# A change to a kernel

A Trainium2 kernel in raw Bass for eight cores. Each change is traced through the code before it is run; then its result is given, and at the end why.

## The inputs

From the reference program:

~~~python
D_MODEL = 1024
BATCH = 4
SEQ = 4096
DEPTH = 1
D_PLE = 256
D_MIX = 2 * D_MODEL
D_SSM = D_MIX // 2
D_CONF = D_MIX - D_SSM
SSM_HEAD_DIM = 64
SSM_HEADS = D_SSM // SSM_HEAD_DIM
SSM_GROUPS = 2
SSM_HPG = SSM_HEADS // SSM_GROUPS
SSM_STATE = 128
SSM_CONV_K = 4
CHUNK = 128
CONF_K = 31
LN_EPS = 1e-5
RMS_EPS = 1e-5
COLS = (D_SSM,
        D_SSM,
        SSM_GROUPS * SSM_STATE,
        SSM_GROUPS * SSM_STATE,
        SSM_HEADS,
        2 * D_CONF,
        D_CONF)
D_IN_PROJ = sum(COLS)
SPLITS = tuple(int(s) for s in np.cumsum(COLS)[:-1])
DEEPNORM_ALPHA = (2.0 * DEPTH) ** 0.25
DEEPNORM_BETA = (8.0 * DEPTH) ** -0.25
def setup_inputs(seed: int = 0) -> dict:
    key = jax.random.key(seed)
    ks = jax.random.split(key, 26)
    nrm = jax.random.normal
    f32 = jnp.float32
    x = nrm(ks[0], (BATCH, SEQ, D_MODEL), f32)
    p = nrm(ks[1], (DEPTH, BATCH, SEQ, D_PLE), f32)
    ln_emb_g = 1.0 + 0.02 * nrm(ks[2], (D_MODEL,), f32)
    ln_emb_b = 0.02 * nrm(ks[3], (D_MODEL,), f32)
    w_in = nrm(ks[4], (DEPTH, D_MODEL, D_IN_PROJ), f32) * D_MODEL ** -0.5
    d_xbc = D_SSM + 2 * SSM_GROUPS * SSM_STATE
    ssm_conv_w = nrm(ks[5], (DEPTH, SSM_CONV_K, d_xbc), f32) * SSM_CONV_K ** -0.5
    ssm_conv_b = 0.02 * nrm(ks[6], (DEPTH, d_xbc), f32)
    dt0 = jnp.exp(jax.random.uniform(ks[7], (DEPTH, SSM_HEADS), f32, np.log(1e-3), np.log(1e-1)))
    dt_bias = dt0 + jnp.log(-jnp.expm1(-dt0))
    a_log = jnp.log(jax.random.uniform(ks[8], (DEPTH, SSM_HEADS), f32, 1.0, 16.0))
    d_skip = 1.0 + 0.1 * nrm(ks[9], (DEPTH, SSM_HEADS), f32)
    ssm_norm_g = 1.0 + 0.02 * nrm(ks[10], (DEPTH, D_SSM), f32)
    b_glu = 0.02 * nrm(ks[11], (DEPTH, 2 * D_CONF), f32)
    conf_conv_w = nrm(ks[12], (DEPTH, CONF_K, D_CONF), f32) * CONF_K ** -0.5
    conf_conv_b = 0.02 * nrm(ks[13], (DEPTH, D_CONF), f32)
    conf_ln_g = 1.0 + 0.02 * nrm(ks[14], (DEPTH, D_CONF), f32)
    conf_ln_b = 0.02 * nrm(ks[15], (DEPTH, D_CONF), f32)
    w_out = nrm(ks[16], (DEPTH, D_MIX, D_MODEL), f32) * (DEEPNORM_BETA * (2.0 / (D_MIX + D_MODEL)) ** 0.5)
    b_out = 0.02 * nrm(ks[17], (DEPTH, D_MODEL), f32)
    ln1_g = 1.0 + 0.02 * nrm(ks[18], (DEPTH, D_MODEL), f32)
    ln1_b = 0.02 * nrm(ks[19], (DEPTH, D_MODEL), f32)
    w_ple_gate = nrm(ks[20], (DEPTH, D_MODEL, D_MODEL), f32) * D_MODEL ** -0.5
    w_ple_proj = nrm(ks[21], (DEPTH, D_PLE, D_MODEL), f32) * (DEEPNORM_BETA * (2.0 / (D_PLE + D_MODEL)) ** 0.5)
    ln2_g = 1.0 + 0.02 * nrm(ks[22], (DEPTH, D_MODEL), f32)
    ln2_b = 0.02 * nrm(ks[23], (DEPTH, D_MODEL), f32)
    return {"x": x, "p": p, "ln_emb_g": ln_emb_g, "ln_emb_b": ln_emb_b, "w_in": w_in,
            "ssm_conv_w": ssm_conv_w, "ssm_conv_b": ssm_conv_b, "dt_bias": dt_bias,
            "a_log": a_log, "d_skip": d_skip, "ssm_norm_g": ssm_norm_g, "b_glu": b_glu,
            "conf_conv_w": conf_conv_w, "conf_conv_b": conf_conv_b, "conf_ln_g": conf_ln_g,
            "conf_ln_b": conf_ln_b, "w_out": w_out, "b_out": b_out, "ln1_g": ln1_g,
            "ln1_b": ln1_b, "w_ple_gate": w_ple_gate, "w_ple_proj": w_ple_proj,
            "ln2_g": ln2_g, "ln2_b": ln2_b}
~~~

## The kernel

This version passes the check below. Parts that the changes do not touch are left out, as marked.

~~~python
import numpy as np
from contextlib import ExitStack
import concourse.bass as bass
import concourse.mybir as mybir
from concourse.bass_utils import run_bass_kernel_spmd
F32 = mybir.dt.float32
BF16 = mybir.dt.bfloat16
I32 = mybir.dt.int32
AF = mybir.ActivationFunctionType
ALU = mybir.AluOpType
D_MODEL = 1024
SEQ = 4096
# ... lines 13 to 33 left out
def seed_rsqrt(e, ve, y, n):
    return e.tensor_scalar(out=y[:, 0:n].bitcast(I32), in0=ve[:, 0:n].bitcast(I32), scalar1=-0.5, scalar2=MAGIC, op0=ALU.mult,
                           op1=ALU.add)
def newton(e, tk, ve, y, tb, n):
    for it in range(2):
# ... lines 39 to 42 left out
        tk.mark(e.tensor_scalar(out=tb[:, 0:n], in0=tb[:, 0:n], scalar1=-0.5, scalar2=1.5, op0=ALU.mult, op1=ALU.add))
# ... lines 44 to 49 left out
def newton_stt(e, tk, ve, y, tb, n):
    for it in range(2):
# ... lines 52 to 55 left out
        last = e.scalar_tensor_tensor(out=y[:, 0:n], in0=tb[:, 0:n], scalar=1.5, in1=y[:, 0:n], op0=ALU.add, op1=ALU.mult)
# ... lines 57 to 79 left out
def phase_ssd(nc, g):
# ... lines 81 to 112 left out
    S = sb(nc, st, "S", [128, 1024], F32)
# ... lines 114 to 135 left out
    def N(name):
        return newsem(nc, sems, "A_" + name)
    const_ld, xin_ld = N("const_ld"), [N(f"xin_ld{j}") for j in range(6)]
    wx_ld, wb_ld, wc_ld, wdt_ld, wz_ld = [N(f"wx_ld{j}") for j in range(4)], N("wb_ld"), N("wc_ld"), N("wdt_ld"), N("wz_ld")
    ident, konst, dg4, dDk, rk, abc_ok, dh_ok = N("ident"), N("konst"), N("dg4"), N("dDk"), N("rk"), N("abc_ok"), N("dh_ok")
    st_ok, rs_ok, xn_ok, lnT, hT_ok, hal_cp = N("st_ok"), N("rs_ok"), N("xn_ok"), N("lnT"), N("hT_ok"), N("hal_cp")
    pj, raw_ok, conv, xc_ok, zd, gz_ok = N("pj"), N("raw_ok"), N("conv"), N("xc_ok"), N("zd"), N("gz_ok")
    dtr, v_ok, e_ok, adt_ok, cum, exi_ok, ex_ok = N("dtr"), N("v_ok"), N("e_ok"), N("adt_ok"), N("cum"), N("exi_ok"), N("ex_ok")
    dec_ok, wpre_ok, chl, chl_ok = N("dec_ok"), N("wpre_ok"), N("chl"), N("chl_ok")
    t3_ok, t3_st, L_ld, R_ld = N("t3_ok"), N("t3_st"), N("L_ld"), [N("R_ld0"), N("R_ld1")]
    xT, bT, xdt_ok, xdd_ok, btm_ok, cbm_ok = N("xT"), N("bT"), N("xdt_ok"), N("xdd_ok"), N("btm_ok"), N("cbm_ok")
    seg, lq_ok, mt_ok, yoff, yo_ev, yd, yt_ok = N("seg"), N("lq_ok"), N("mt_ok"), N("yoff"), N("yo_ev"), N("yd"), N("yt_ok")
    snew, sdec, sadd, sbf_ok = N("snew"), N("sdec"), N("sadd"), N("sbf_ok")
    ytg, ss_ok, rms_ok, yn_ok, ynT, ys_ok, ys_st = N("ytg"), N("ss_ok"), N("rms_ok"), N("yn_ok"), N("ynT"), N("ys_ok"), [N("ys_st0"), N("ys_st1")]
    yn_last = N("yn_last")
    gb, ga, hb, sg_ok, s1_ok, u_ok, u_st = N("gb"), N("ga"), N("hb"), N("sg_ok"), N("s1_ok"), N("u_ok"), [N("u_st0"), N("u_st1")]
    sgh_ok, uh_ok, uh_st = N("sgh_ok"), N("uh_ok"), [N("uh_st0"), N("uh_st1")]
    tkd, tkp, tka = Tick(N("dve_chain")), Tick(N("pool_chain")), Tick(N("act_chain"))
# ... lines 154 to 246 left out
    def pool(e):
# ... lines 248 to 257 left out
        e.tensor_copy(out=g.identb[:, :], in_=g.identf[:, :]).then_inc(ident, 1)
# ... lines 259 to 312 left out
        e.tensor_scalar(out=NEGM[:, :, :], in0=U[:, :].unsqueeze(1).to_broadcast([128, 4, 128]), scalar1=30000.0, scalar2=-30000.0,
                        op0=ALU.mult, op1=ALU.add).then_inc(rk, 1)
# ... lines 315 to 330 left out
        for s in range(5, 9):
            if s == 5:
# ... lines 333 to 336 left out
                tkp.mark(e.tensor_tensor(out=d32, in0=g.identf[:, 0:32], in1=g.identf[:, 32:64], op=ALU.add))
                tkp.wait(e)
                tkp.mark(e.tensor_tensor(out=d32, in0=d32, in1=g.identf[:, 64:96], op=ALU.add))
                tkp.wait(e)
                tkp.mark(e.tensor_tensor(out=d32, in0=d32, in1=g.identf[:, 96:128], op=ALU.add))
# ... lines 342 to 346 left out
            for h in range(2):
# ... lines 348 to 385 left out
                tkp.mark(e.tensor_scalar(out=rve[:, :], in0=ss[pr % 2][:, :], scalar1=1.0 / 512.0, scalar2=RMS_EPS,
                                         op0=ALU.mult, op1=ALU.add))
# ... lines 388 to 403 left out
    def dve(e):
# ... lines 405 to 414 left out
        def hT_evac(r):
# ... lines 416 to 423 left out
            for k in range(8):
                ins = e.tensor_scalar(out=g.hT[:, q % 4, k, (r % 2) * 256:(r % 2) * 256 + 256].rearrange("p (a t) -> p a t", a=2),
                                      in0=src[:, :, k, :], scalar1=g.g0fm[:, k:k + 1], scalar2=g.b0fm[:, k:k + 1],
                                      op0=ALU.mult, op1=ALU.add)
            ins.then_inc(hT_ok, 1)
        def raw_ev(n):
# ... lines 430 to 438 left out
            elif m < 10 or q > 4:
# ... lines 440 to 449 left out
        def soft_a(src, n, c0):
            k = n // 16
            tkd.wait(e)
            tkd.mark(e.tensor_tensor(out=v3(v_[:, 0:n], k), in0=v3(src, k), in1=dtb[:, :].unsqueeze(1).to_broadcast([128, k, 16]),
                                     op=ALU.add))
# ... lines 455 to 458 left out
        def soft_b1(n):
# ... lines 460 to 467 left out
            tkd.mark(e.tensor_scalar(out=p_[:, 0:n], in0=w_[:, 0:n], scalar1=1.0 / 11.0, scalar2=1.0 / 9.0,
                                     op0=ALU.mult, op1=ALU.add))
# ... lines 470 to 478 left out
        def soft_b4(dst, n):
# ... lines 480 to 484 left out
            tkd.mark(e.scalar_tensor_tensor(out=dst[:, 0:n], in0=p_[:, 0:n], scalar=2.0, in1=v_[:, 0:n], op0=ALU.mult,
                                            op1=ALU.add))
# ... lines 487 to 516 left out
        def xdd_pre(c):
# ... lines 518 to 520 left out
            e.tensor_tensor(out=v3(xdd[c % 2][:, :]), in0=v3(g.psb(2)[:, :]), in1=bc(wpre[:, c * 16:(c + 1) * 16], 64),
                            op=ALU.mult).then_inc(xdd_ok, 1)
        def xdt_ev(c):
# ... lines 524 to 529 left out
            e.tensor_tensor(out=v3(xdt[c % 2][:, :]), in0=v3(g.psb(2)[:, :]),
                            in1=bc(dtq[q % 2][:, (c % 4) * 16:(c % 4) * 16 + 16], 64), op=ALU.mult).then_inc(xdt_ok, 1)
        def bcb_ev(c):
# ... lines 533 to 537 left out
            tkd.mark(e.tensor_copy(out=B_tm[c % 2][:, :], in_=g.psb(3)[:, 0:256]))
# ... lines 539 to 563 left out
        def yd_add(c):
            mi = c - 16
            for gg in range(2):
# ... lines 567 to 569 left out
                e.tensor_tensor(out=yt[c % 2][:, sl], in0=yt[c % 2][:, sl], in1=g.PS[6 + gg][:, :],
                                op=ALU.add).then_inc(yt_ok, 1)
        def s_add(c):
            mi = c - 16
            e.wait_ge(sdec, mi + 1)
            for gg in range(2):
                e.wait_ge(snew, 32 + 2 * mi + gg + 1)
                sl = slice(gg * 512, (gg + 1) * 512)
                e.tensor_tensor(out=S[:, sl], in0=S[:, sl], in1=g.PS[4 + gg][:, :], op=ALU.add).then_inc(sadd, 1)
        def glu(i):
# ... lines 580 to 589 left out
            e.scalar_tensor_tensor(out=u_fm[i % 2], in0=g.PS[1][:, :].rearrange("p (t f) -> p f t", f=4), scalar=g.bga[:, i:i + 1],
                                   in1=sgA.rearrange("p (t f) -> p f t", f=4), op0=ALU.add, op1=ALU.mult).then_inc(u_ok, 1)
        def halo_glu(i):
# ... lines 593 to 597 left out
            tkd.mark(e.scalar_tensor_tensor(out=sgh, in0=g.PS[3][:, 416:448], scalar=g.bga[:, i:i + 1], in1=sgh, op0=ALU.add,
# ... lines 599 to 615 left out
        for n in range(NB):
# ... lines 617 to 633 left out
            if n == 17:
# ... lines 635 to 637 left out
                for d in (1, 2, 4, 8):
                    tkd.wait(e)
                    ins = e.tensor_tensor(out=p_[:, 0:256 - 16 * d], in0=p_[:, 0:256 - 16 * d], in1=p_[:, 16 * d:256], op=ALU.add)
# ... lines 641 to 733 left out
        tkd.mark(e.tensor_scalar(out=rve[:, :], in0=ss[1][:, :], scalar1=1.0 / 512.0, scalar2=RMS_EPS, op0=ALU.mult, op1=ALU.add))
# ... lines 735 to 746 left out
    def act(e):
# ... lines 748 to 784 left out
        def btm(c):
# ... lines 786 to 788 left out
            e.activation(out=B_tm[c % 2][:, :], in_=g.psb(3)[:, 0:256], func=AF.Copy).then_inc(btm_ok, 1)
# ... lines 790 to 798 left out
        def sbf(mi):
# ... lines 800 to 802 left out
            e.activation(out=Sbf[:, :], in_=S[:, :], func=AF.Copy).then_inc(sbf_ok, 1)
# ... lines 804 to 814 left out
        def ys_ev(c):
# ... lines 816 to 819 left out
            e.activation(out=ysT[c % 2][:, :, :], in_=g.psb(2)[:, :].rearrange("p (a b) -> p a b", a=8),
                         func=AF.Copy).then_inc(ys_ok, 1)
# ... lines 822 to 929 left out
        for gg in range(2):
            ins = e.activation(out=yn[0][:, gg * 512:(gg + 1) * 512], in_=yt[0][:, gg * 512:(gg + 1) * 512], func=AF.Copy,
# ... lines 932 to 936 left out
    def pe(e):
        cnt = {"z": 0}
        def ln_T(r):
# ... lines 940 to 942 left out
            for a in range(2):
                for k in range(8):
                    ins = e.transpose(out=g.psb(4 + a)[:, k * 128:(k + 1) * 128], in_=xn[r % 2][:, a, k * 128:(k + 1) * 128],
                                      identity=g.identb[:, :])
# ... lines 947 to 999 left out
        def x_T(c):
            q, j = c // 4, c % 4
            for ct in range(8):
                ins = e.transpose(out=g.psb(2)[:, ct * 128:(ct + 1) * 128], in_=XC(q)[:, ct, j * 128:(j + 1) * 128],
                                  identity=g.identb[:, :])
            ins.then_inc(xT, 1)
        def b_T(c):
            q, j = c // 4, c % 4
            for b in range(2):
                ins = e.transpose(out=g.psb(3)[:, b * 128:(b + 1) * 128], in_=XC(q)[:, 8 + b, j * 128:(j + 1) * 128],
                                  identity=g.identb[:, :])
# ... lines 1011 to 1036 left out
        def segm(c, qq):
# ... lines 1038 to 1049 left out
            e.matmul(g.PS[4 + n % 2][:, :], lhsT=g.identb[:, :], rhs=NEGM[:, :, :].rearrange("p a b -> p (a b)"), start=True,
# ... lines 1051 to 1092 left out
        def yn_T(c):
# ... lines 1094 to 1101 left out
            for ct in range(8):
                ins = e.transpose(out=g.psb(2)[:, ct * 128:(ct + 1) * 128], in_=yn[c % 2][:, ct * 128:(ct + 1) * 128],
                                  identity=g.identb[:, :])
# ... lines 1105 to 1224 left out
                    if h == 0:
                        dt_raw(s)
                    else:
                        cums(s)
                segm(c1, 2)
                segm(c1, 3)
                if c0 >= 18:
                    yn_T(c0 - 1)
                if P:
                    convo(b)
                y_off(c0)
                if P:
                    z_unit(s, *zo[0])
                    convo(b + 1)
                y_diag(c0)
                if P:
                    z_unit(s, *zo[1])
                    convo(b + 2)
                if s == 8:
                    glu(3 * h + 1)
                if c0 < 31:
                    s_new(c0)
                if s == 8:
                    glu(3 * h + 2)
                if P:
                    proj(b + 3)
                    cnt["raw"] = b + 4
                    z_unit(s, *zo[2])
                    convo(b + 3)
                y_off(c1)
                if P:
                    proj(b + 4)
                    cnt["raw"] = b + 5
                y_diag(c1)
                if P:
                    convo(b + 4)
                    z_unit(s, *zo[3])
                if c1 < 31:
                    s_new(c1)
                if P:
                    proj(b + 5)
                    cnt["raw"] = b + 6
                    convo(b + 5)
        glu(6)
        glu(7)
        yn_T(30)
        yn_T(31)
    with nc.Block() as block:
        block.sync(sp)
        block.gpsimd(pool)
        block.vector(dve)
        block.scalar(act)
        block.tensor(pe)
    end_phase(nc, sems)
    st.close()
def phase_conf(nc, g):
    st = ExitStack()
    sems = []
    Wb, Wa = g.W1, g.W2
    Wcg = sb(nc, st, "Wcg", [128, 8, 1024], BF16)
    W31 = sb(nc, st, "W31", [128, 32, 8, 32, 4], BF16)
    W0 = sb(nc, st, "W0", [128, 32, 32, 2], BF16)
    ut = g.ut
    cvo = sb(nc, st, "cvo", [128, 4, 1024], F32)
    nn = [sb(nc, st, f"nn{j}", [128, 1024], F32) for j in range(2)]
    u_fm = [sb(nc, st, f"u_fm{j}", [128, 4, 128], BF16) for j in range(2)]
    sg = g.xq[:, :, :].rearrange("p a b -> p (a b)")[:, 4352:5376].bitcast(F32)
    gy = [sb(nc, st, f"gy{j}", [128, 1024], BF16) for j in range(2)]
    CB, CG, CL = (sb(nc, st, n, [128, 1024], F32) for n in ("CB", "CG", "CL"))
    bga, bgb = g.bga, g.bgb
    bst = [sb(nc, st, f"bstB{j}", [128, 2, 6], F32) for j in range(4)]
    mv = sb(nc, st, "mvB", [128, 4, 2], F32)
    ve, tb = sb(nc, st, "veB", [128, 4], F32), sb(nc, st, "tbB", [128, 4], F32)
    lr, ln = sb(nc, st, "lrB", [128, 4], F32), sb(nc, st, "lnB", [128, 4], F32)
    def N(name):
        return newsem(nc, sems, "B_" + name)
    cb_ld, bc_ld = N("cb_ld"), N("bc_ld")
    wg_ld = [N(f"wg_ld{j}") for j in range(2)]
    w31_d = N("w31_d")
    gb, ga, sg_ok, u_ok, u_st = N("gb"), N("ga"), N("sg_ok"), N("u_ok"), [N("u_st0"), N("u_st1")]
# ... lines 1305 to 1310 stand in the diff
    def sp(e):
        def store_u(qq, i):
            P = 8 * (qq - 1) + i
            e.wait_ge(u_ok, P + 1)
            e.dma_start(out=g.U_d[:, i * 128:(i + 1) * 128, 8 + 128 * qq:136 + 128 * qq].rearrange("f c t -> c f t"),
                        in_=u_fm[P % 2][:, :, :]).then_inc(u_st[P % 2], 16)
        def load_u(qq, h):
            for j in range(2):
                e.wait_ge(u_st[j], 16 * (4 * (qq - 1) + 2 * h + 2))
            e.wait_ge(cv, 8 * (qq - 1) + 4 * h + 4)
            for f in range(4):
                e.dma_start(out=ut[f * 32:(f + 1) * 32, 16 * h:16 * h + 16, :],
                            in_=g.U_d[f, h * 512:(h + 1) * 512, 128 * qq:128 * qq + 136].rearrange("(b c) t -> c b t", c=32)
                            ).then_inc(ut_ld[h], 16)
        e.dma_start(out=CB[:, :], in_=g.cbbc_d[:, :]).then_inc(cb_ld, 16)
        for q in range(3):
            for i in range(4):
                store_u(q + 1, i)
                if q == 0 and i == 0:
                    for t_, d_ in ((CG, g.cgbc_d), (CL, g.clbc_d)):
                        e.dma_start(out=t_[:, :], in_=d_[:, :]).then_inc(bc_ld, 16)
            load_u(q + 1, 0)
            for i in range(4, 8):
                store_u(q + 1, i)
            load_u(q + 1, 1)
    def w31_part(e, blk):
        e.tensor_tensor(out=W31[:, blk, :, :, :],
                        in0=g.taps[:, blk, 4:36].rearrange("p (j s) -> p j s", s=4).unsqueeze(2).to_broadcast([128, 8, 32, 4]),
                        in1=g.d32x[:, :, :].unsqueeze(1).to_broadcast([128, 8, 32, 4]), op=ALU.mult).then_inc(w31_d, 1)
    def pool(e):
        e.wait_ge(cv, 1)
        for j in range(2):
            e.dma_start(out=Wcg[:, :, j * 512:(j + 1) * 512],
                        in_=g.w_in[:, 4624 + j * 512:5136 + j * 512].rearrange("(k p) n -> p k n", p=128)).then_inc(wg_ld[j], 16)
        e.wait_ge(bc_ld, 32)
        def beta(n):
            x = nn[n % 2]
            e.wait_ge(ng_ok, n + 1)
            e.tensor_tensor(out=x[:, :], in0=x[:, :], in1=CL[:, :], op=ALU.add).then_inc(nb_ok, 1)
        for q in range(4):
            if q == 3:
                e.wait_ge(gb, 24)
                e.wait_ge(ga, 24)
# ... lines 1354 to 1367 stand in the diff
            e.wait_ge(sg_ok, P + 1)
            if P > 0:
                e.wait_ge(u_ok, P)
            tkd.mark(e.tensor_scalar_add(out=sg[:, :], in0=g.PS[2 * (P % 2)][:, :], scalar1=1.0))
            tkd.wait(e)
            e.wait_ge(ga, P + 1)
            if P >= 2:
                e.wait_ge(u_st[P % 2], 16 * (P // 2))
            e.scalar_tensor_tensor(out=u_fm[P % 2][:, :, :], in0=g.PS[2 * (P % 2) + 1][:, :].rearrange("p (t f) -> p f t", f=4),
                                   scalar=bga[:, i:i + 1], in1=sg[:, :].rearrange("p (t f) -> p f t", f=4), op0=ALU.add,
                                   op1=ALU.mult).then_inc(u_ok, 1)
        def conv_ev(q, gI):
            G = 8 * q + gI
            e.wait_ge(cv, G + 1)
            if q > 0 and gI == 0:
                e.wait_ge(nr_ok, 4 * q)
            e.tensor_tensor(out=cvo[:, :, gI * 128:(gI + 1) * 128].rearrange("p s (b c) -> p b s c", c=32),
                            in0=g.PS[4 + G % 2][:, :].rearrange("p (b c s) -> p b s c", b=4, s=4),
                            in1=CB[:, gI * 128:(gI + 1) * 128].rearrange("p (b c) -> p b c", c=32).unsqueeze(2).to_broadcast([128, 4, 4, 32]),
                            op=ALU.add).then_inc(cv_ok, 1)
        def half_stats(q, psi, c):
            e.wait_ge(cv_ok, 8 * q + 4 * c + 4)
            if q > 0:
                e.wait_ge(rs_ok, q)
            tkd.mark(e.bn_stats(out=bst[psi][:, c, :], in_=cvo[:, 3 - psi, c * 512:(c + 1) * 512]))
        def conv_stats(q, gI):
            conv_ev(q, gI)
            if gI >= 4:
                half_stats(q, gI - 4, 0)
        def stats(q):
            for psi in range(4):
                half_stats(q, psi, 1)
            tkd.wait(e)
            for psi in range(4):
                tkd.mark(e.bn_aggr(out=mv[:, psi, :], in_=bst[psi][:, :, :]))
            tkd.wait(e)
            if q > 0:
                e.wait_ge(nr_ok, 4 * q)
            tkd.mark(e.tensor_scalar_add(out=ve[:, :], in0=mv[:, :, 1], scalar1=LN_EPS))
            tkd.wait(e)
            tkd.mark(seed_rsqrt(e, ve, lr, 4))
            tkd.wait(e)
            tkd.mark(newton_stt(e, tkd, ve, lr, tb, 4))
            tkd.wait(e)
            e.scalar_tensor_tensor(out=ln[:, :], in0=mv[:, :, 0], scalar=-1.0, in1=lr[:, :], op0=ALU.mult,
                                   op1=ALU.mult).then_inc(rs_ok, 1)
# ... lines 1414 to 1419 stand in the diff
                        in1=g.d32x[:, :, 0:2].unsqueeze(1).to_broadcast([128, 32, 32, 2]), op=ALU.mult).then_inc(w31_d, 1)
        def part(gI):
            for blk in range(4 * gI, 4 * gI + 4):
                w31_part(e, blk)
        part(0)
        for i in range(4):
            glu(1, i)
            for gI in (2 * i, 2 * i + 1):
                if gI < 7:
                    part(gI + 1)
                if gI == 0:
                    e.wait_ge(cb_ld, 16)
                conv_stats(0, gI)
        for q in range(4):
            if q > 0:
                for i in range(4):
                    conv_stats(q, 2 * i)
                    if q < 3:
# ... lines 1438 to 1455 stand in the diff
            e.wait_ge(gb, P + 1)
            e.activation(out=g.PS[2 * (P % 2)][:, :], in_=g.PS[2 * (P % 2)][:, :], func=AF.Tanh, bias=bgb[:, i:i + 1],
                         scale=0.5).then_inc(sg_ok, 1)
# ... lines 1459 to 1465 stand in the diff
        def silu_g(n, h):
            e.wait_ge(gt, 2 * n + h + 1)
            if n >= 2 and h == 0:
# ... lines 1469 to 1475 stand in the diff
            e.wait_ge(yT, n + 1)
            e.activation(out=tokens(q, psi), in_=g.psb(7)[:, :].rearrange("p (a b) -> p a b", a=8), func=AF.Copy).then_inc(yc_ok, 1)
        for q in range(4):
            for i in range(4):
                if q < 3:
# ... lines 1481 to 1498 stand in the diff
            if first and P >= 2:
                e.wait_ge(u_ok, P - 1)
            for k in range(8):
                ins = e.matmul(g.PS[bank][:, :], lhsT=W[:, k, i * 128:(i + 1) * 128], rhs=g.hT[:, qq, k, :], start=(k == 0), stop=(k == 7))
            ins.then_inc(sem, 1)
        def glu_b(qq, i):
            half(qq, i, Wb, 2 * (i % 2), True, gb)
        def glu_a(qq, i):
            half(qq, i, Wa, 2 * (i % 2) + 1, False, ga)
        def conv(q, gI):
            G = 8 * q + gI
            if gI % 4 == 0:
                e.wait_ge(ut_ld[gI // 4], 64 * (q + 1))
            if G >= 2:
                e.wait_ge(cv_ok, G - 1)
            if q == 0:
                e.wait_ge(w31_d, 4 * gI + 5)
            for b in range(4):
                blk = 4 * gI + b
                o = b * 128
                for j in range(8, 0, -1):
                    e.matmul(g.PS[4 + G % 2][:, o:o + 128], lhsT=ut[:, blk, j:j + 128],
                             rhs=W31[:, blk, j - 1, :, :].rearrange("p a b -> p (a b)"), start=(j == 8), stop=False)
                ins = e.matmul(g.PS[4 + G % 2][:, o:o + 128].rearrange("p (c s) -> p c s", s=4)[:, :, 2:4], lhsT=ut[:, blk, 0:128],
                               rhs=W0[:, blk, :, :].rearrange("p a b -> p (a b)"), start=False, stop=True)
            ins.then_inc(cv, 1)
        def gate(n, h):
            q, psi = n // 4, n % 4
            if n == 0:
                e.wait_ge(wg_ld[h], 16)
            if 2 * n + h >= 1:
                e.wait_ge(g_ok, 2 * n + h)
            x = tokens(q, psi)
            for k in range(8):
# ... lines 1533 to 1543 stand in the diff
                if q > 0:
                    conv(q, 2 * i)
                if q < 3:
                    glu_b(q + 1, i)
                    glu_a(q + 1, i)
                if q == 0:
                    conv(q, 2 * i)
                if q > 0 and i == 0:
                    y_T(4 * q - 1)
                conv(q, 2 * i + 1)
            for i in range(4):
                n = 4 * q + i
                if q < 3:
                    glu_b(q + 1, 4 + i)
# ... lines 1558 to 1566 stand in the diff
        block.gpsimd(pool)
        block.vector(dve)
        block.scalar(act)
        block.tensor(pe)
    end_phase(nc, sems)
    st.close()
def phase_out(nc, g):
    NP = NCH // 2
    st = ExitStack()
    sems = []
    Wo = [W[:, :, :].rearrange("p a b -> p (a b)").rearrange("p (k n) -> p k n", k=16) for W in (g.W1, g.W2)]
    Wg = [sb(nc, st, f"Wg{j}", [128, 8, 512], BF16) for j in range(2)]
    Wp = sb(nc, st, "Wp", [128, 2, 1024], BF16)
    G0, G1, B1, G2, B2 = (sb(nc, st, n, [128, 1024], F32) for n in ("G0", "G1", "B1", "G2", "B2"))
    B0rows = sb(nc, st, "B0rows", [33, 1024], BF16)
    ngfm = sb(nc, st, "ngfm", [128, 8], F32)
    pT = sb(nc, st, "pT", [128, 2, NM], BF16)
    ys = [sb(nc, st, f"ys{j}", [128, 8, 256], BF16) for j in range(2)]
    xr = [sb(nc, st, f"xr{j}", [128, 1024], F32) for j in range(6)]
    h1 = [sb(nc, st, f"h1{j}", [128, 1024], F32) for j in range(6)]
    h1b = [sb(nc, st, f"h1b{j}", [128, 1024], BF16) for j in range(2)]
    h1T = [sb(nc, st, f"h1T{j}", [128, 8, 128], BF16) for j in range(2)]
    sg = [sb(nc, st, f"sgC{j}", [128, 512], F32) for j in range(2)]
    bst = [sb(nc, st, f"bstC{j}", [128, 2, 6], F32) for j in range(2)]
    def lnset(n):
        return {"mv": [sb(nc, st, f"{n}mv{j}", [128, 2, 2], F32) for j in range(2)],
                "tb": sb(nc, st, n + "tb", [128, 2], F32),
                "nm": sb(nc, st, n + "nm", [128, 2], F32),
                "r": [sb(nc, st, f"{n}r{j}", [128, 2], F32) for j in range(2)],
                "n": [sb(nc, st, f"{n}n{j}", [128, 2], F32) for j in range(2)]}
    l1, l2 = lnset("l1"), lnset("l2")
    f1, f2, hf = h1[0], h1[1], h1[2]
    def N(name):
        return newsem(nc, sems, "C_" + name)
    const_ld, row_ld, g0_ld, x_ld, ys_ld = N("const_ld"), N("row_ld"), N("g0_ld"), [N(f"x_ld{j}") for j in range(6)], [N("ys_ld0"), N("ys_ld1")]
    wo_ld, wg_ld, wp_ld, p_ld = g.wo_ld, [N(f"wg_ld{j}") for j in range(2)], N("wp_ld"), N("p_ld")
    kon_p, kon_d, wsc = N("kon_p"), N("kon_d"), N("wsc")
    t0_ok, g0_ok, op, r_ok = N("t0_ok"), N("g0_ok"), N("op"), N("r_ok")
    rs1, n1_ok, g1_ok, b1_ok, hb_ok, hT, h1_ok = N("rs1"), N("n1_ok"), N("g1_ok"), N("b1_ok"), N("hb_ok"), N("hT"), N("h1_ok")
    gt, pl, sg_ok, ra, rb = N("gt"), N("pl"), N("sg_ok"), N("ra"), N("rb")
    rs2, o_ok, og, ob, out_st = N("rs2"), N("o_ok"), N("og"), N("ob"), [N(f"out_st{j}") for j in range(6)]
    g1_d, b1_d, og_d, ob_d = N("g1_d"), N("b1_d"), N("og_d"), N("ob_d")
    tkd = Tick(N("dve_chain"))
    def sp(e):
        def load_x(m):
            if m >= 6:
                e.wait_ge(n1_ok, m - 5)
            e.dma_start(out=xr[m % 6][:, :], in_=g.xa[NM + m * 128:NM + (m + 1) * 128, :]).then_inc(x_ld[m % 6], 16)
        def load_ys(t):
            if t >= 2:
                e.wait_ge(op, 4 * (t - 1))
            e.dma_start(out=ys[t % 2][:, :, :], in_=g.YS_d[:, :, t * 256:(t + 1) * 256]).then_inc(ys_ld[t % 2], 16)
        def store(m):
            if m < NCH - 1:
                e.wait_ge(ob, m + 1)
            else:
                e.wait_ge(ob_d, 1)
            e.dma_start(out=g.out_d[m * 128:(m + 1) * 128, :], in_=h1[m % 6][:, :]).then_inc(out_st[m % 6], 16)
        for t_, d_ in ((f1[0:33, :], g.b0row_d), (f2[0:33, :], g.boutrow_d), (ngfm[:, :], g.ngfm_d)):
            e.dma_start(out=t_, in_=d_[:, :]).then_inc(row_ld, 16)
        load_ys(0)
        e.dma_start(out=G0[:, :], in_=g.g0bc_d[:, :]).then_inc(g0_ld, 16)
        for m in range(4):
            load_x(m)
        for t_, d_ in ((G1, g.g1bc_d), (B1, g.b1bc_d), (G2, g.g2bc_d), (B2, g.b2bc_d)):
            e.dma_start(out=t_[:, :], in_=d_[:, :]).then_inc(const_ld, 16)
        load_ys(1)
        for t in range(2, NP):
            load_x(2 * t)
            load_x(2 * t + 1)
            load_ys(t)
            if t >= 4:
                store(2 * t - 8)
                store(2 * t - 7)
        for m in range(2 * NP - 8, 2 * NP):
            store(m)
        for j in range(6):
            e.wait_ge(out_st[j], 16 * len(range(j, NCH, 6)))
    def pool(e):
        e.memset(g.ones33[:, :], 1.0).then_inc(kon_p, 1)
# ... lines 1647 to 1658 left out
        def scale_out(m):
# ... lines 1660 to 1663 left out
            e.tensor_tensor(out=o[:, :], in0=o[:, :], in1=B2[:, :], op=ALU.add).then_inc(ob, 1)
        def affine1(m):
# ... lines 1666 to 1669 left out
            e.tensor_tensor(out=x[:, :], in0=x[:, :], in1=B1[:, :], op=ALU.add).then_inc(b1_ok, 1)
# ... lines 1671 to 1685 left out
    def dve(e):
# ... lines 1687 to 1692 left out
        def chain(s, t, normed, done, bank):
# ... lines 1694 to 1702 left out
            for it in range(2):
# ... lines 1704 to 1710 left out
                tkd.mark(e.scalar_tensor_tensor(out=y if it == 0 else yp, in0=tb, scalar=1.5, in1=yp, op0=ALU.add, op1=ALU.mult))
# ... lines 1712 to 1714 left out
        def r_add(m, nb):
# ... lines 1716 to 1718 left out
            e.tensor_tensor(out=xr[m % 6][:, sl], in0=xr[m % 6][:, sl], in1=g.PS[(2 * m + nb) % 3][:, :], op=ALU.add).then_inc(r_ok, 1)
# ... lines 1720 to 1722 left out
        def hT_ev(m):
# ... lines 1724 to 1726 left out
            e.tensor_copy(out=h1T[m % 2][:, :, :], in_=g.psb(3)[:, :].rearrange("p (a b) -> p a b", a=8)).then_inc(h1_ok, 1)
# ... lines 1728 to 1731 left out
        def r2b(m):
            for nb in range(2):
# ... lines 1734 to 1737 left out
                e.scalar_tensor_tensor(out=h1[m % 6][:, sl], in0=h1[m % 6][:, sl], scalar=ALPHA, in1=g.PS[6 + nb][:, :], op0=ALU.mult,
                                       op1=ALU.add).then_inc(rb, 1)
            e.wait_ge(rb, 2 * m + 2)
            stats(h1[m % 6], l2, m)
        def affine(m, count, first, a, b, sem_a, sem_b):
# ... lines 1743 to 1746 left out
            e.tensor_tensor(out=x[:, :], in0=x[:, :], in1=b[:, :], op=ALU.add).then_inc(sem_b, 1)
        e.wait_ge(row_ld, 48)
        e.wait_ge(kon_p, 2)
        tkd.mark(e.scalar_tensor_tensor(out=f1[0:33, :], in0=f1[0:33, :], scalar=ALPHA, in1=f2[0:33, :], op0=ALU.mult, op1=ALU.add))
# ... lines 1751 to 1790 left out
    def act(e):
# ... lines 1792 to 1805 left out
        def hb(m):
            if m < NCH - 2:
                e.wait_ge(b1_ok, m + 1)
            elif m == NCH - 2:
# ... lines 1810 to 1814 left out
            e.activation(out=h1b[m % 2][:, :], in_=h1[m % 6][:, :], func=AF.Copy).then_inc(hb_ok, 1)
# ... lines 1816 to 1846 left out
    def pe(e):
# ... lines 1848 to 1868 left out
        def h_T(m):
# ... lines 1870 to 1874 left out
            for k in range(8):
                ins = e.transpose(out=g.psb(3)[:, k * 128:(k + 1) * 128], in_=h1b[m % 2][:, k * 128:(k + 1) * 128], identity=g.identb[:, :])
# ... lines 1877 to 1924 left out
def build():
# ... lines 1926 to 1951 left out
    with ExitStack() as st:
        g.st = st
        g.PSt = st.enter_context(nc.psum_tensor("bank", [128, 8, 512], F32))
        g.PS = [g.PSt[:, i, :] for i in range(8)]
        def psb(i):
            return g.PSt[:, i, :].bitcast(BF16)
        g.psb = psb
        R = "right"
        g.identf = sb(nc, st, "identf", [128, 128], F32, R)
        g.identb = sb(nc, st, "identb", [128, 128], BF16, R)
# ... lines 1962 to 2043 left out
    for core in range(8):
# ... lines 2045 to 2048 left out
    for core in range(8):
# ... lines 2050 to 2052 left out
~~~

## The check

Each version is built for the chip and then run in the instruction-level simulator with its race detector on. The run must end, and the outputs must be finite and agree with the reference within bounds. A version can fail by a data race, a semaphore race, a deadlock, NaN or inf, wrong values, a read of memory that it has not written, or a refusal by the build. The simulator fills memory that was never written with NaN and refuses most reads of bytes that still belong to an earlier tile. The race detector takes semaphore waits and drains, with what follows from them, as order. Queue order serves between TensorE's matmuls and transposes, except in the row-tile case below; on another engine it does not order a compute instruction's write after an earlier compute instruction's read, whatever the distance. It also counts as data races, when nothing orders them, two engines on one PSUM bank and 32-partition quadrant, reads included; two matmuls from different row tiles of one tiling mode into one bank and quadrant; and two Pool instructions in which different Q7 cores both read or both write the same 16 partitions, the cores being counted from each operand's start partition. A wait on an engine's compute instruction covers its earlier compute instructions. Most reads of SBUF or PSUM bytes last written under another tensor's name are refused, padding included.

## Change 1, to the kernel above

~~~diff
--- before.py
+++ after.py
@@ -1305,6 +1305,7 @@
     ut_ld, cv, cv_ok, rs_ok, nr_ok = g.ut_ld, N("cv"), N("cv_ok"), N("rs_ok"), N("nr_ok")
     ng_ok, nb_ok, ns_ok, y_ok, yT, yc_ok = N("ng_ok"), N("nb_ok"), N("ns_ok"), N("y_ok"), N("yT"), N("yc_ok")
     gt, g_ok = N("gt"), N("g_ok")
+    lb_ok, ly_ok = N("lb_ok"), N("ly_ok")
     tkd, tkp, tka = Tick(N("dve_chain")), Tick(N("pool_chain")), Tick(N("act_chain"))
     def tokens(q, psi):
         return g.hT[:, q, :, :].rearrange("p k (t f) -> p k f t", f=4)[:, :, psi, :]
@@ -1354,14 +1355,12 @@
                 for j, W in enumerate((g.W1, g.W2)):
                     e.dma_start(out=W[:, :, :].rearrange("p a b -> p (a b)").rearrange("p (k n) -> p k n", k=16),
                                 in_=g.w_out[:, j * 512:(j + 1) * 512].rearrange("(k p) n -> p k n", p=128)).then_inc(g.wo_ld[j], 16)
-            beta(4 * q)
-            for psi in range(4):
-                n = 4 * q + psi
-                e.wait_ge(ns_ok, n + 1)
-                e.wait_ge(g_ok, 2 * n + 2)
-                e.tensor_tensor(out=gy[n % 2][:, :], in0=gy[n % 2][:, :], in1=nn[n % 2][:, :], op=ALU.mult).then_inc(y_ok, 1)
-                if psi < 3:
-                    beta(n + 1)
+            else:
+                for n in range(4 * q, 4 * q + 4):
+                    beta(n)
+                    e.wait_ge(ns_ok, n + 1)
+                    e.wait_ge(g_ok, 2 * n + 2)
+                    e.tensor_tensor(out=gy[n % 2][:, :], in0=gy[n % 2][:, :], in1=nn[n % 2][:, :], op=ALU.mult).then_inc(y_ok, 1)
     def dve(e):
         def glu(qq, i):
             P = 8 * (qq - 1) + i
@@ -1414,6 +1413,18 @@
         def gam(n):
             e.wait_ge(nr_ok, n + 1)
             e.tensor_tensor(out=nn[n % 2][:, :], in0=nn[n % 2][:, :], in1=CG[:, :], op=ALU.mult).then_inc(ng_ok, 1)
+        def last_beta(n):
+            x = nn[n % 2]
+            e.wait_ge(ng_ok, n + 1)
+            e.tensor_tensor(out=x[:, :], in0=x[:, :], in1=CL[:, :], op=ALU.add).then_inc(lb_ok, 1)
+        def last_mult(n):
+            e.wait_ge(ns_ok, n + 1)
+            e.wait_ge(g_ok, 2 * n + 2)
+            e.tensor_tensor(out=gy[n % 2][:, :], in0=gy[n % 2][:, :], in1=nn[n % 2][:, :], op=ALU.mult).then_inc(ly_ok, 1)
+        def yc_ev(n, k0, k1):
+            e.wait_ge(yT, n + 1)
+            e.tensor_copy(out=tokens(3, n % 4)[:, k0:k1, :], in_=g.psb(7)[:, k0 * 128:k1 * 128].rearrange("p (a b) -> p a b", a=k1 - k0)
+                          ).then_inc(yc_ok, 1)
         e.wait_ge(g.d32_ok, 1)
         e.wait_ge(g.tap_ld, 48)
         e.tensor_tensor(out=W0[:, :, :, :], in0=g.taps[:, :, 2:4].unsqueeze(2).to_broadcast([128, 32, 32, 2]),
@@ -1438,18 +1449,26 @@
                         glu(q + 1, i)
                     conv_stats(q, 2 * i + 1)
             stats(q)
-            for i in range(4):
-                n = 4 * q + i
-                if q < 3:
+            if q < 3:
+                for i in range(4):
+                    n = 4 * q + i
+                    if n == 0:
+                        e.wait_ge(bc_ld, 32)
+                    gam(n)
                     glu(q + 1, 4 + i)
-                if n == 0:
-                    e.wait_ge(bc_ld, 32)
-                gam(n)
-                if q == 3 and i > 0:
-                    e.wait_ge(yT, n)
-                    e.tensor_copy(out=tokens(q, i - 1), in_=g.psb(7)[:, :].rearrange("p (a b) -> p a b", a=8)).then_inc(yc_ok, 1)
-        e.wait_ge(yT, 16)
-        e.tensor_copy(out=tokens(3, 3), in_=g.psb(7)[:, :].rearrange("p (a b) -> p a b", a=8)).then_inc(yc_ok, 1)
+        for n in (12, 13):
+            gam(n)
+            last_beta(n)
+        last_mult(12)
+        gam(14)
+        last_beta(14)
+        last_mult(13)
+        gam(15)
+        last_beta(15)
+        last_mult(14)
+        last_mult(15)
+        yc_ev(14, 0, 8)
+        yc_ev(15, 0, 4)
     def act(e):
         def sig_b(qq, i):
             P = 8 * (qq - 1) + i
@@ -1459,7 +1478,9 @@
         def norm(n):
             q, psi = n // 4, n % 4
             e.wait_ge(rs_ok, q + 1)
-            if n >= 2:
+            if n >= 14:
+                e.wait_ge(ly_ok, n - 13)
+            elif n >= 2:
                 e.wait_ge(y_ok, n - 1)
             e.activation(out=nn[n % 2][:, :], in_=cvo[:, 3 - psi, :], func=AF.Identity, bias=ln[:, psi:psi + 1],
                          scale=lr[:, psi:psi + 1]).then_inc(nr_ok, 1)
@@ -1469,7 +1490,10 @@
                 e.wait_ge(yT, n - 1)
             e.activation(out=gy[n % 2][:, h * 512:(h + 1) * 512], in_=g.PS[6][:, :], func=AF.Silu).then_inc(g_ok, 1)
         def silu_n(n):
-            e.wait_ge(nb_ok, n + 1)
+            if n < 12:
+                e.wait_ge(nb_ok, n + 1)
+            else:
+                e.wait_ge(lb_ok, n - 11)
             e.activation(out=nn[n % 2][:, :], in_=nn[n % 2][:, :], func=AF.Silu).then_inc(ns_ok, 1)
         def yc_ev(n):
             q, psi = n // 4, n % 4
@@ -1481,18 +1505,36 @@
                     sig_b(q + 1, i)
                 if q > 0 and i == 0:
                     yc_ev(4 * q - 1)
-            for i in range(4):
-                n = 4 * q + i
-                if q < 3:
+            if q < 3:
+                for i in range(4):
+                    n = 4 * q + i
                     sig_b(q + 1, 4 + i)
-                silu_g(n, 0)
-                if i > 0:
-                    silu_n(n - 1)
-                silu_g(n, 1)
-                norm(n)
-                if i > 0 and q < 3:
-                    yc_ev(n - 1)
-            silu_n(4 * q + 3)
+                    if i > 0:
+                        silu_n(n - 1)
+                    silu_g(n, 0)
+                    norm(n)
+                    silu_g(n, 1)
+                    if i > 0:
+                        yc_ev(n - 1)
+                silu_n(4 * q + 3)
+        for n in (12, 13):
+            silu_g(n, 0)
+            silu_g(n, 1)
+            norm(n)
+        silu_n(12)
+        norm(14)
+        silu_n(13)
+        silu_g(14, 0)
+        silu_g(14, 1)
+        norm(15)
+        silu_n(14)
+        yc_ev(12)
+        silu_g(15, 0)
+        silu_g(15, 1)
+        silu_n(15)
+        yc_ev(13)
+        e.wait_ge(yT, 16)
+        e.activation(out=tokens(3, 3)[:, 4:8, :], in_=g.psb(6)[:, 512:1024].rearrange("p (a b) -> p a b", a=4), func=AF.Copy)
     def pe(e):
         def half(qq, i, W, bank, first, sem):
             P = 8 * (qq - 1) + i
@@ -1533,11 +1575,16 @@
                 ins = e.matmul(g.PS[6][:, :], lhsT=x[:, k, :], rhs=Wcg[:, k, h * 512:(h + 1) * 512], start=(k == 0), stop=(k == 7))
             ins.then_inc(gt, 1)
         def y_T(n):
-            e.wait_ge(y_ok, n + 1)
+            if n < 12:
+                e.wait_ge(y_ok, n + 1)
+            else:
+                e.wait_ge(ly_ok, n - 11)
             if n > 0:
                 e.wait_ge(yc_ok, n)
+            if n == 15:
+                e.wait_ge(g_ok, 32)
             for k in range(8):
-                ins = e.transpose(out=g.psb(7)[:, k * 128:(k + 1) * 128], in_=gy[n % 2][:, k * 128:(k + 1) * 128], identity=g.identb[:, :])
+                ins = e.transpose(out=g.psb(7 if n < 15 or k < 4 else 6)[:, k * 128:(k + 1) * 128], in_=gy[n % 2][:, k * 128:(k + 1) * 128], identity=g.identb[:, :])
             ins.then_inc(yT, 1)
         for q in range(4):
             for i in range(4):
@@ -1558,9 +1605,12 @@
                 gate(n, 0)
                 if q < 3:
                     glu_a(q + 1, 4 + i)
+                elif i > 1:
+                    y_T(n - 2)
                 gate(n, 1)
-                if i > 0:
+                if q < 3 and i > 0:
                     y_T(n - 1)
+        y_T(14)
         y_T(15)
     with nc.Block() as block:
         block.sync(sp)
~~~

### Trace

1. Hunks in order.
 - Two semaphores, `lb_ok` and `ly_ok`.
 - Pool: `beta` and the gy multiply now run only for n = 0..11, each beta directly before its own multiply. At q = 3 only the W1/W2 loads remain.
 - DVE: new `last_beta`, `last_mult` and `yc_ev`. `gam` moves ahead of `glu` for q < 3, and a straight tail covers n = 12..15.
 - ACT: `norm` and `silu_n` wait on the new semaphores at the end. The q < 3 order changes, and the tail is unrolled with an uncounted copy from bank 6.
 - PE: `y_T` waits on `ly_ok` for n >= 12, splits n = 15 over banks 7 and 6, and y_T(12..15) move.

2. Pool, q < 3. Can beta(n+1) behind multiply(n) block the ring?
 - Multiply n needs `ns_ok` n+1 and `g_ok` 2n+2.
 - ACT runs `silu_n(n-1)`, `silu_g(n,0)`, `norm(n)`, `silu_g(n,1)`, `yc_ev(n-1)`.
 - At n = 5: silu_n(4) needs nb_ok 5, from beta(4), from ng_ok 5. gam(4) precedes it and needs only norm(4), one trip earlier.
 - norm(5) needs y_ok 4, which is multiply 3. Its silu_n(3) ended the q = 0 pass, and its gate values are complete.
 - yc_ev(4) needs yT 5. y_T(4) follows gate(5,1), and its y_ok 5 needs silu_n(4), already issued, and g_ok 10.
 No wait points forward.

3. DVE, `gam(n)` now before `glu(q+1,4+i)`. Could norm(n) need that very glu?
 - norm(n) follows sig_b(q+1,4+i), which needs gb P+1. PE's `half` waits `u_ok` P-1, meaning glu P-2. DVE has already issued through glu P-1.
 - gate(n,0) sits behind glu_b only, and glu_a adds no u_ok wait, since `first` is False.
 - For n = 0 the bc_ld wait still precedes gam. Its value 32 covers both CG and CL, so last_beta's new DVE read of CL has its bytes.
 This is closed by the u_ok distance of two.

4. Tail queues, as the code gives them.
 - PE: gate 12,0; 12,1; 13,0; 13,1; 14,0; y_T 12; gate 14,1; 15,0; y_T 13; gate 15,1; y_T 14; y_T 15.
 - ACT: g12, norm12, g13, norm13, n12, norm14, n13, g14, norm15, n14, yc12, g15, n15, yc13, final copy (g = silu_g pair, n = silu_n).
 - DVE: gam/beta 12, gam/beta 13, mult12, gam/beta 14, mult13, gam/beta 15, mult14, mult15, yc14, half of yc15.

5. Does the tail deadlock? The values by hand:
 - silu_g(12,0) wants yT 11; silu_g(13,0) wants yT 12. y_T(11) ran in the first q = 3 loop, after y_ok 12. norm13 wants y_ok 12, the pool's final value.
 - silu_n(12) wants lb_ok 1. mult12 wants ns_ok 13 and g_ok 26, and gives ly_ok 1. The gam13 ahead of mult12 wants nr_ok 14, and norm13 precedes silu_n(12) on ACT.
 - norm14 wants ly_ok 1. silu_n(13) wants lb_ok 2, already issued.
 - gate(14,0) wants g_ok 28, present after g13. silu_g(14,0) wants gt 29 and yT 13. y_T(12) wants ly_ok 1 and yc_ok 12, the latter from yc_ev(11).
 - norm15 wants ly_ok 2: mult13, after gam14 on nr_ok 15 from norm14. silu_n(14) wants lb_ok 3.
 - yc12 gives yc_ok 13. y_T(13) wants that and ly_ok 2, giving yT 14. silu_g(15,0) wants yT 14 and gt 31; gate(15,0) wants g_ok 30.
 - silu_n(15) wants lb_ok 4, which comes before mult14 on DVE. yc13 gives yc_ok 14.
 - y_T(14) wants ly_ok 3 and yc_ok 14. DVE yc14 gives 15. y_T(15) wants ly_ok 4, yc_ok 15 and g_ok 32, giving yT 16.
 Every wait has an earlier producer.

6. Is nn or gy overwritten too early in the tail?
 - nn[0] is read by mult12 and next written by norm14, after ly_ok 1. gam14 follows norm14 by nr_ok 15, which also orders DVE's own write after its mult12 read. nn[1] is the same with ly_ok 2.
 - last_beta waits `ng_ok` n+1, so DVE's back-to-back read after write is fenced. silu_n waits lb_ok, and mult waits ns_ok.
 - gy[0] goes from mult12 to y_T(12), and silu_g(14,0) waits yT 13. gy[1] goes through yT 14.
 All slots are fenced.

7. PSUM banks. The Trainium skill's PSUM page makes any two engines in one bank and quadrant a collision, even on disjoint columns.
 - Bank 7: ACT reads 12 and 13, and DVE reads 14. y_T(13), (14) and (15) wait yc_ok 13, 14 and 15. After yT 16 only DVE reads bank 7.
 - Bank 6: y_T(15), k = 4..7, writes bf16 columns 512..1023, following silu_g(15,1) through g_ok 32. ACT reads exactly 512:1024 after yT 16. No DVE access touches bank 6.
 - Transposed pairs are contiguous and even, so each element keeps its address. A bf16 PSUM read is legal on both engines.
 The yT increment rides k = 7, and the task's rule that a wait covers earlier instructions includes the bank 7 transposes.

8. `yc_ok` is incremented by two engines. Can 14 or 15 be met by the wrong one? DVE's first increment needs yT 15, hence y_T(14), hence yc_ok 14 from ACT. DVE's second needs yT 16, behind yc_ok 15. The counts have one reading. lb_ok and ly_ok have DVE alone.

9. hT writes. `tokens(3,3)` is written by DVE for k 0..3 and by ACT for k 4..7, which are disjoint rows of 512. gate(15,*) read them earlier on PE, before yT 16. yc12 writes psi = 0 elements while gate 15 reads psi = 3: different elements.

10. The final ACT copy carries no increment, so who waits for it before phase_out reads hT? No printed wait reaches yc_ok 16 in the before version either, so the Block end and `end_phase` order that last evacuation. The body of `end_phase` is left out, so this rests on the phase boundary covering engine completion rather than a semaphore value.

11. Operands: the fp32 by bf16 multiplies, the copies and the activations are legal on their engines, and two small semaphores add no SBUF. Removed pool and DVE waits all have counterparts in the new tail. The riskiest access is y_T(15) into bank 6, closed by `e.wait_ge(g_ok, 32)`. What remains is the unprinted phase boundary. The forecast is a pass.

Verdict before the run: it passes the check (chance of passing: 90 in 100).

### Result

The version passed the check. It also gave the right result on a Trainium2 chip.

## Why change 1 passed

A near version failed with a data race:

~~~text
PsumBankConflict: PSUM bank conflict (core 0): DVE READ(bank) and the earlier Activation READ(bank) both use PSUM bank 7, partitions 0-31, and nothing orders them: the earlier instruction is Activation instruction #500 and engine DVE is only synchronized with Activation instructions through #499.
Prior Instruction I-9140 : ACT Activation out=[dt.bfloat16@hT_s_set+14339:[[16384, 128], [4, 512]]] in=[dt.bfloat16@bank_set+7680:[[8192, 128], [1, 512]], 0, 1, 0] func=ActivationFunctionType.Copy 
Current Instruction I-8904 : DVE TensorCopy out=[dt.bfloat16@hT_s_set+12291:[[16384, 128], [4, 512]]] in=[dt.bfloat16@bank_set+7168:[[8192, 128], [1, 512]]]  update:S[B_yc_ok]++1
~~~

From that version to this one:

~~~diff
--- before.py
+++ after.py
@@ -1535,5 +1535,5 @@
         yc_ev(13)
         e.wait_ge(yT, 16)
-        e.activation(out=tokens(3, 3)[:, 4:8, :], in_=g.psb(7)[:, 512:1024].rearrange("p (a b) -> p a b", a=4), func=AF.Copy)
+        e.activation(out=tokens(3, 3)[:, 4:8, :], in_=g.psb(6)[:, 512:1024].rearrange("p (a b) -> p a b", a=4), func=AF.Copy)
     def pe(e):
         def half(qq, i, W, bank, first, sem):
@@ -1582,6 +1582,8 @@
             if n > 0:
                 e.wait_ge(yc_ok, n)
+            if n == 15:
+                e.wait_ge(g_ok, 32)
             for k in range(8):
-                ins = e.transpose(out=g.psb(7)[:, k * 128:(k + 1) * 128], in_=gy[n % 2][:, k * 128:(k + 1) * 128], identity=g.identb[:, :])
+                ins = e.transpose(out=g.psb(7 if n < 15 or k < 4 else 6)[:, k * 128:(k + 1) * 128], in_=gy[n % 2][:, k * 128:(k + 1) * 128], identity=g.identb[:, :])
             ins.then_inc(yT, 1)
         for q in range(4):
~~~

The weakest spot is the last token tile, whose evacuation is shared by two engines. `yc_ev(15, 0, 4)` on DVE and the closing ACT copy into `tokens(3, 3)[:, 4:8, :]` both start on yT 16, with no wait between them.

In the near version both read bank 7: the message gives ACT at element 7680 and DVE at 7168, 512 elements each, both inside the bank that starts at 7168. The columns are disjoint, but the checker counts two engines on one bank and quadrant, reads included, and the Trainium skill's PSUM page reports read against read as a collision too.

Here `g.psb(7 if n < 15 or k < 4 else 6)` sends k = 4..7 to bank 6, and ACT reads `g.psb(6)[:, 512:1024]`. The two engines then stay in different banks.

Bank 6 was last used by `gate(15, 1)` and read by `silu_g(15, 1)`. The added `e.wait_ge(g_ok, 32)` states directly that the transposes come after that read, since two silu_g per tile over 16 tiles give 32; the wait for `ly_ok` 4 implies it as well, because `last_mult(15)` itself waits for `g_ok` 32. `ins.then_inc(yT, 1)` on k = 7 follows all eight transposes, so yT 16 covers both banks. yT 16 also follows yc_ok 15, so DVE's earlier read of bank 7 is over.

The trace in hindsight. Step 7 decided it: it separated the bank 7 reader from the bank 6 reader and found `g_ok` 32 guarding bank 6. Step 1 is wrong on one point: only `y_T(12)` and `y_T(13)` change place in PE's order, while `y_T(14)` and `y_T(15)` still follow `gate(15, 1)`, as before. Step 10 holds: the printed waits on `yc_ok` end at 15 in both versions. It leaves out that the before version's last copy at least carried `.then_inc(yc_ok, 1)`, while the new ACT copy carries none. Its conclusion rested on the Block end and the left-out body of `end_phase`. The pass settles that doubt for the checker, and the correct chip run is consistent with it. The other steps' counts hold against the printed code: g_ok 32, gt 29 and 31, ly_ok 1 to 4, yc_ok 12 to 15.

To carry over. When one PSUM tile's evacuation is split between two engines on the same semaphore value, with no wait between them, check that the halves lie in different banks or different 32-partition quadrants, and that a bank newly borrowed is waited free of its previous reader before TensorE writes it.
